# A change to a kernel

A Trainium2 kernel in raw Bass. Each change is traced through the code before it is run; then its result is given, and at the end why.

## The inputs

From the reference program:

~~~python
D_MODEL = 1024
BATCH = 1
SEQ = 2048
DEPTH = 2
D_MIX = D_MODEL
DN_HEADS = 4
DN_HEAD_K = 128
DN_HEAD_V = 128
DN_QK = DN_HEADS * DN_HEAD_K
DN_V = DN_HEADS * DN_HEAD_V
DN_CONV_DIM = 2 * DN_QK + DN_V
CONV_K = 5
DN_CHUNK = 64
N_DIR = 2
ATT_HEADS = 8
ATT_KV_HEADS = 2
ATT_HEAD_DIM = 64
ATT_Q = ATT_HEADS * ATT_HEAD_DIM
ATT_KV = ATT_KV_HEADS * ATT_HEAD_DIM
Q_BLOCK = 128
ROPE_THETA = 10000.0
GRID_W = 64
EPS = 1e-6
IN_SIZES = (DN_CONV_DIM, DN_V, N_DIR * DN_HEADS, N_DIR * DN_HEADS, ATT_Q, ATT_KV, ATT_KV, ATT_Q)
IN_COLS = sum(IN_SIZES)
kernel_name = "hybrid_deltanet_gqa_axial_encoder"
_drawn_inputs = setup_inputs
def setup_inputs(seed: int = 0) -> dict:
    key = jax.random.key(seed)
    ks = jax.random.split(key, 12)
    f32 = jnp.float32
    x = jax.random.normal(ks[0], (BATCH, SEQ, D_MODEL), f32)
    norm_w = 1.0 + 0.02 * jax.random.normal(ks[1], (DEPTH, D_MODEL), f32)
    w_in = jax.random.normal(ks[2], (DEPTH, D_MODEL, IN_COLS), f32) * D_MODEL ** -0.5
    conv_w = jax.random.normal(ks[3], (DEPTH, CONV_K, DN_CONV_DIM), f32) * CONV_K ** -0.5
    a_log = jnp.log(jax.random.uniform(ks[4], (DEPTH, N_DIR, DN_HEADS), f32, 1.0, 16.0))
    dt = jnp.exp(jax.random.uniform(ks[5], (DEPTH, N_DIR, DN_HEADS), f32, np.log(1e-3), np.log(1e-1)))
    dt_bias = dt + jnp.log(-jnp.expm1(-dt))
    dn_norm_w = 1.0 + 0.02 * jax.random.normal(ks[6], (DEPTH, DN_HEAD_V), f32)
    q_norm_w = 1.0 + 0.02 * jax.random.normal(ks[7], (DEPTH, ATT_HEAD_DIM), f32)
    k_norm_w = 1.0 + 0.02 * jax.random.normal(ks[8], (DEPTH, ATT_HEAD_DIM), f32)
    w_out = jax.random.normal(ks[9], (DEPTH, D_MIX, D_MODEL), f32) * D_MIX ** -0.5
    final_norm_w = 1.0 + 0.02 * jax.random.normal(ks[10], (D_MODEL,), f32)
    return {"x": x, "norm_w": norm_w, "w_in": w_in, "conv_w": conv_w, "a_log": a_log,
            "dt_bias": dt_bias, "dn_norm_w": dn_norm_w, "q_norm_w": q_norm_w, "k_norm_w": k_norm_w,
            "w_out": w_out, "final_norm_w": final_norm_w}
def setup_inputs(seed=0):
    import zlib
    import numpy as np
    out = dict(_drawn_inputs(seed))
    spreads = {}
    factors = {'norm_w': 3.069,
     'dn_norm_w': 4.839,
     'q_norm_w': 8.0,
     'k_norm_w': 8.0,
     'final_norm_w': 2.918}
    for name, (base, spread) in spreads.items():
        noise = np.random.default_rng([zlib.crc32(name.encode()), seed]).standard_normal(out[name].shape)
        drawn = base * np.exp(spread * noise) if base else spread * noise
        out[name] = __import__('jax').numpy.asarray(drawn.astype(out[name].dtype))
    for name, factor in factors.items():
        out[name] = (out[name] * factor).astype(out[name].dtype)
    return out
~~~

## The kernel

This version passes the check below. Parts that the changes do not touch are left out, as marked.

~~~python
from contextlib import ExitStack, contextmanager
import numpy as np
import concourse.bass as bass
from concourse import mybir
P = 128
F32 = mybir.dt.float32
F32R = mybir.dt.float32r
ALU = mybir.AluOpType
ACT = mybir.ActivationFunctionType
AX = mybir.AxisListType
SEQ = 2048
D_MODEL = 1024
# ... lines 13 to 21 left out
DN_HEADS = 4
N_DIR = 2
# ... lines 24 to 59 left out
def load_input(nc, a, c):
    with ExitStack() as stack, semaphores(nc, "x_loaded0 x_loaded1 x_stored0 x_stored1 squared summed passed") as s:
# ... lines 62 to 65 left out
        with nc.Block() as block:
            @block.sync
            def _(sp):
# ... lines 69 to 79 left out
            def _(act):
# ... lines 81 to 86 left out
            def _(dve):
# ... lines 88 to 93 left out
def token_scales(nc, a, c, when):
    with ExitStack() as stack, semaphores(nc, "sums root scale turned copied stored") as s:
# ... lines 96 to 100 left out
        with nc.Block() as block:
            @block.tensor
            def _(pe):
# ... lines 104 to 110 left out
            def _(act):
# ... lines 112 to 115 left out
            def _(dve):
# ... lines 117 to 121 left out
            def _(sp):
                sp.wait_ge(s["copied"], 1)
                sp.dma_start(a.x_scale.rearrange("(c p) -> c p", p=P), rows[:]).then_inc(s["stored"], 16)
                sp.wait_ge(s["stored"], 16)
def input_projection(nc, a, c, l):
# ... lines 127 to 130 left out
    with ExitStack() as stack, semaphores(nc, names) as s:
# ... lines 132 to 147 left out
        with nc.Block() as block:
            @block.sync
            def _(sp):
# ... lines 151 to 178 left out
            def _(pe):
# ... lines 180 to 182 left out
                for k in range(KT):
# ... lines 184 to 191 left out
                    for w, h in ((w_hi, h_hi), (w_hi, h_lo), (w_lo, h_hi)):
                        for n in range(NQ):
                            mm = nc.tensor.matmul(ps[:, n, :], w[:, 0, k, :], h[:, k, n * QB:(n + 1) * QB],
                                                  start=(k == 0 and w is w_hi and h is h_hi), stop=(k == KT - 1 and w is w_lo))
                mm.then_inc(s["proj_done"], 2)
                def tile_half(i, u, half, sums=()):
# ... lines 198 to 202 left out
                    for k in range(KT):
                        for w, h in ((w_hi, h_hi), (w_hi, h_lo), (w_lo, h_hi)):
                            if between:
                                between.pop(0)()
                            for n in range(2):
                                at = half * HALF + n * QB
                                mm = nc.tensor.matmul(
                                    ps[:, 2 * half + n, :], w[:, u, k, :], h[:, k, at:at + QB],
                                    start=(k == 0 and w is w_hi and h is h_hi), stop=(k == KT - 1 and w is w_lo))
# ... lines 212 to 237 left out
            def _(pool):
# ... lines 239 to 246 left out
            def _(act):
# ... lines 248 to 301 left out
            def _(dve):
# ... lines 303 to 378 left out
def token_inputs(nc, a, c, l):
    names = ("loaded ba_turned act_step dve_step summed g_copied turned copied stored att_root "
# ... lines 381 to 383 left out
    with ExitStack() as stack, semaphores(nc, names) as s:
# ... lines 385 to 418 left out
        with nc.Block() as block:
            @block.sync
            def _(sp):
# ... lines 422 to 432 left out
                sp.dma_start(a.b_rows.rearrange("c i t -> (c i) t"), rows[:, 0, :]).then_inc(s["stored"], 16)
                sp.wait_ge(s["copied"], 3)
                qk = a.qk_rows.rearrange("r (c p) -> (r c) p", p=P)
                sp.dma_start(qk[0:P], rows[:, 1, :]).then_inc(s["stored"], 16)
                sp.dma_start(qk[P:n_att], rows[0:n_att - P, 2, :]).then_inc(s["stored"], 16)
                sp.wait_ge(s["stored"], 48)
# ... lines 439 to 443 left out
            def _(pool):
# ... lines 445 to 449 left out
            def _(pe):
# ... lines 451 to 493 left out
            def _(act):
# ... lines 495 to 515 left out
                def store(t):
                    act.wait_ge(s["lo"], t + 1)
                    dst = a.att_q if t < N_QK - 1 else a.att_k
                    for half in range(2):
                        head = (2 * t if t < N_QK - 1 else 0) + half
                        part = slice(half * DH, (half + 1) * DH)
                        for src, at in ((hi, 0), (lo, DH)):
                            act.dma_start(dst[head, at:at + DH], src[part, t % 2, :].bitcast(F32)) \
                                .then_inc(s[f"stored{t % 2}"], 16)
                for t in range(N_QK):
                    act.wait_ge(s["scaled"], t + 1)
                    if t >= 2:
                        act.wait_ge(s[f"stored{t % 2}"], 64 * (t // 2))
# ... lines 529 to 535 left out
            def _(dve):
# ... lines 537 to 675 left out
def delta_net(nc, a, c, l):
# ... lines 677 to 682 left out
    with ExitStack() as stack, semaphores(nc, names) as s:
        b = Buffers(nc, stack, "dn")
        pair = lambda name: b.sbuf(name, [P, N_DIR, DN_HEADS, P])
# ... lines 686 to 691 left out
        dd, dt, state = (pair(n) for n in ("dd", "dt", "state"))
# ... lines 693 to 703 left out
        bank = lambda n: ps[:, n, :].rearrange("p (h t) -> p h t", h=DN_HEADS)
# ... lines 705 to 708 left out
        with nc.Block() as block:
            @block.sync
            def _(sp):
# ... lines 712 to 770 left out
                def load_blocks(tile, kind, i, loaded, stored):
                    group = sum(i >= last for _, last in GROUP_STEPS)
                    sp.wait_ge(stored, 32 * (group + 1))
# ... lines 774 to 858 left out
            def _(pe):
# ... lines 860 to 982 left out
            def _(act):
# ... lines 984 to 1056 left out
            def _(pool):
# ... lines 1058 to 1138 left out
            def _(dve):
# ... lines 1140 to 1202 left out
                    nc.vector.tensor_tensor(state[:, side], se[:, side], chain(side), ALU.add).then_inc(s[f"state{side}"], 1)
                def mean_squares(side, j):
                    n = N_DIR * (j - FIRST_VISITS) + side
                    dve.wait_ge(s["squared"], n + 1)
                    if j > FIRST_VISITS:
                        dve.wait_ge(s["inv_mean"], j - FIRST_VISITS)
                    nc.vector.tensor_reduce(mean[:, side, :], sq[:, side], AX.X, ALU.add).then_inc(s["summed"], 1)
                    dve.wait_ge(s["summed"], n + 1)
                    nc.vector.scalar_tensor_tensor(out=mean[:, side, :], in0=mean[:, side, :], scalar=1.0 / DN_D,
                                                   in1=c.q_eps[:, :, chunk_of(side, j)], op0=ALU.mult, op1=ALU.add) \
                        .then_inc(s["mean"], 1)
                def inverse_root(j):
                    dve.wait_ge(s["root"], j - FIRST_VISITS + 1)
                    if j > FIRST_VISITS:
                        dve.wait_ge(s["normed"], N_DIR * (j - FIRST_VISITS))
                    nc.vector.reciprocal(inv_mean[:], mean[:]).then_inc(s["inv_mean"], 1)
                def gate(side, j):
                    dve.wait_ge(s[f"o_turned{side}"], j - FIRST_VISITS + 1)
                    dve.wait_ge(s["z_loaded"], 32 * (j - FIRST_VISITS + 1))
                    dve.wait_ge(s["norm_loaded"], 16)
                    if j > FIRST_VISITS:
                        dve.wait_ge(s["y_stored"], 32 * (j - FIRST_VISITS))
                    nc.vector.scalar_tensor_tensor(out=ot[:, side], in0=outer(side), scalar=norm[:, 0:1], in1=z[:, side],
                                                   op0=ALU.mult, op1=ALU.mult).then_inc(s[f"gated{side}"], 1)
                done = 0
                for n in range(NC):
                    products(n)
                    if n == 6:
                        prepare_lanes(0)
                    if n == 14:
                        scale_lanes(0)
                    if n in LOCAL_COLS:
                        g, count = LOCAL_COLS[n]
                        eliminate(g, done, count)
                        done += count
                    if n == 13:
                        prepare_lanes(1)
                for side in SIDES:
                    masked_blocks(side, 0)
                for k in (1, 2, 3):
                    for side in SIDES:
                        update(side, 0, k)
                    if k == 1:
                        prepare_lanes(2)
                scale_lanes(1)
                for j in range(NC):
                    more = j + 1 < NC
                    if j > FIRST_VISITS:
                        for side in SIDES:
                            mean_squares(side, j - 1)
                    for side in SIDES:
                        remainder(side, j)
                    if j > FIRST_VISITS:
                        inverse_root(j - 1)
                    if more:
                        for side in SIDES:
                            masked_blocks(side, j + 1)
                    if j > FIRST_VISITS:
                        for side in SIDES:
                            gate(side, j - 1)
                    if more:
                        for side in SIDES:
                            update(side, j + 1, 1)
                    for side in SIDES:
                        visit(side, j)
                    if more:
                        for side in SIDES:
                            update(side, j + 1, 2)
                    for side in SIDES:
                        new_state(side, j)
                    if more:
                        for side in SIDES:
                            update(side, j + 1, 3)
                    if j in PREPARED:
                        prepare_lanes(PREPARED[j])
                    if j in SCALED:
                        scale_lanes(SCALED[j])
                for side in SIDES:
                    mean_squares(side, NC - 1)
                inverse_root(NC - 1)
# ... lines 1283 to 1289 stand in the diff
SLOTS = 4
K_ROWS = DH + NQ
FIRST_BANKS = 6
def attention(nc, a, c, l):
    names = ("max_part turned negated unit_done unit_read v_loaded const_loaded ones_set k2_ones v_high v_split "
             "scores_done exp_done hi_done lo_done pv_done o_copied o_stored0 o_stored1 k_loaded0 k_loaded1 "
             "k_start k_first0 k_first1 passed "
             + " ".join(f"q_loaded{u} q2_loaded{u}" for u in range(SLOTS)))
    NB = ATT_HEADS * NQ
    ROUNDS = NB // SLOTS
    with ExitStack() as stack, semaphores(nc, names) as s:
        b = Buffers(nc, stack, "att")
        k1 = b.sbuf("k1", [P, KV_HEADS, SEQ], F32R)
        k2 = b.sbuf("k2", [K_ROWS, KV_HEADS, SEQ], F32R)
        v = b.sbuf("v", [P, NC, KV_HEADS, DH])
        v_hi = b.sbuf("v_hi", [P, KV_HEADS, NC, DH + 1], F32R)
        v_lo = b.sbuf("v_lo", [P, KV_HEADS, NC, DH + 1], F32R)
        quarter = b.sbuf("quarter", [NQ, NQ, P])
        q1 = b.sbuf("q1", [P, SLOTS, QB], F32R)
        q2 = b.sbuf("q2", [K_ROWS, SLOTS, QB], F32R)
        probs = b.sbuf("probs", [P, 2, 2, QB])
        p_hi = b.sbuf("p_hi", [P, SLOTS, 2, QB], F32R)
        p_lo = b.sbuf("p_lo", [P, SLOTS, 2, QB], F32R)
        part = b.sbuf("part", [P, NQ, NQ])
        top = b.sbuf("top", [P, NQ])
        o = b.sbuf("o", [DH + 1, 2, QB])
        ps = b.banks()
        with nc.Block() as block:
            @block.sync
            def _(sp):
                def load_q(j, slot):
                    head = (slot % 2) * GROUP + j // 2
                    at = (j % 2 * 2 + slot // 2) * QB
                    sp.dma_start(q1[:, slot, :].bitcast(F32), a.att_q[head, :, bass.ds(at, QB)]) \
                        .then_inc(s[f"q_loaded{slot}"], 16)
                    sp.dma_start(q2[0:DH, slot, :].bitcast(F32), a.att_q[head, 0:DH, bass.ds(at, QB)]) \
                        .then_inc(s[f"q2_loaded{slot}"], 16)
                def store(j, slot):
                    head = (slot % 2) * GROUP + j // 2
                    at = (j % 2 * 2 + slot // 2) * QB
                    sp.dma_start(a.att_o[head, :, bass.ds(at, QB)], o[:, slot % 2, :]).then_inc(s[f"o_stored{slot % 2}"], 16)
                sp.dma_start(k1[0:DH, 0, 0:QB].bitcast(F32), a.att_k[0, 0:DH, 0:QB]).then_inc(s["k_start"], 16)
                sp.dma_start(k1[DH:P, 0, 0:QB].bitcast(F32), a.att_k[0, 0:DH, 0:QB]).then_inc(s["k_start"], 16)
                load_q(0, 0)
                sp.dma_start(k1[0:DH, 0, QB:SEQ].bitcast(F32), a.att_k[0, 0:DH, QB:SEQ]).then_inc(s["k_first0"], 16)
                sp.dma_start(k1[DH:P, 0, QB:SEQ].bitcast(F32), a.att_k[0, 0:DH, QB:SEQ]).then_inc(s["k_first0"], 16)
                sp.dma_start(quarter[:], a.quarter).then_inc(s["const_loaded"], 16)
                sp.dma_start(k2[0:DH, 0, :].bitcast(F32), a.att_k[0, DH:P]).then_inc(s["k_loaded0"], 16)
                sp.dma_start(k1[0:DH, 1, :].bitcast(F32), a.att_k[1, 0:DH]).then_inc(s["k_first1"], 16)
                sp.dma_start(k1[DH:P, 1, :].bitcast(F32), a.att_k[1, 0:DH]).then_inc(s["k_first1"], 16)
                load_q(0, 1)
                sp.dma_start(v[:], a.att_v).then_inc(s["v_loaded"], 16)
                sp.dma_start(k2[0:DH, 1, :].bitcast(F32), a.att_k[1, DH:P]).then_inc(s["k_loaded1"], 16)
                for slot in range(2, SLOTS):
                    load_q(0, slot)
                with sp.Fori(0, ROUNDS - 1) as j:
                    for slot in range(SLOTS):
                        wait_in_loop(sp, s, "scores_done", (j * SLOTS + slot + 1) * PAIRS)
                        load_q(j + 1, slot)
                        wait_in_loop(sp, s, "o_copied", j * SLOTS + slot + 1)
                        store(j, slot)
                for slot in range(SLOTS):
                    sp.wait_ge(s["o_copied"], NB - SLOTS + slot + 1)
                    store(ROUNDS - 1, slot)
                for kv in range(2):
                    sp.wait_ge(s[f"o_stored{kv}"], 16 * (NB // 2))
            @block.gpsimd
            def _(pool):
                nc.gpsimd.memset(v_hi[:, :, :, DH:DH + 1].bitcast(F32), 1.0).then_inc(s["ones_set"], 1)
                nc.gpsimd.memset(v_lo[:, :, :, DH:DH + 1].bitcast(F32), 0.0).then_inc(s["ones_set"], 1)
                for kv in range(KV_HEADS):
                    pool.wait_ge(s["v_high"], kv + 1)
                    nc.gpsimd.tensor_tensor(v_lo[:, kv, :, 0:DH], v[:, :, kv, :], v_hi[:, kv, :, 0:DH].bitcast(F32),
                                            ALU.subtract).then_inc(s["v_split"], 1)
            @block.tensor
            def _(pe):
                def max_unit(j, slot, u):
                    tile, keys = u // NQ, u % NQ
                    n = j * SLOTS + slot
                    if u == 0:
                        pe.wait_ge(s[f"q_loaded{slot}"], 16 * j + 16)
                    pe.wait_ge(s["unit_read"], n * N_UNITS + u + 1)
                    nc.tensor.matmul(ps[:, 4 + u % 2, :], q1[:, slot, tile * P:(tile + 1) * P],
                                     k1[:, slot % 2, keys * QB:(keys + 1) * QB], start=True, stop=True) \
                        .then_inc(s["unit_done"], 1)
                def first_unit(u):
                    keys, tile = u // NQ, u % NQ
                    if u >= FIRST_BANKS:
                        pe.wait_ge(s["unit_read"], 2 + u - FIRST_BANKS + 1)
                    nc.tensor.matmul(ps[:, u % FIRST_BANKS, :], q1[:, 0, tile * P:(tile + 1) * P],
                                     k1[:, 0, keys * QB:(keys + 1) * QB], start=True, stop=True) \
                        .then_inc(s["unit_done"], 1)
                def turn_max(j, slot):
                    pe.wait_ge(s["max_part"], j * SLOTS + slot + 1)
                    nc.tensor.transpose(ps[0:NQ, 7, 0:P], top[:], c.ident[:]).then_inc(s["turned"], 1)
                def scores(j, slot, pair):
                    pe.wait_ge(s["exp_done"], (j * SLOTS + slot) * PAIRS + pair + 1)
                    if pair == 0:
                        pe.wait_ge(s[f"q2_loaded{slot}"], 16 * j + 16)
                        pe.wait_ge(s["negated"], j * SLOTS + slot + 1)
                    for m in range(2):
                        keys = slice((2 * pair + m) * P, (2 * pair + m + 1) * P)
                        out = ps[:, 2 * (pair % 2) + m, :]
                        nc.tensor.matmul(out, k1[:, slot % 2, keys], q1[:, slot, :], start=True, stop=False)
                        mm = nc.tensor.matmul(out, k2[:, slot % 2, keys], q2[:, slot, :], start=False, stop=True)
                    mm.then_inc(s["scores_done"], 1)
                def values(j, slot, pair, first=False):
                    n = j * SLOTS + slot
                    pe.wait_ge(s["lo_done"], n * PAIRS + pair + 1 + 2)
                    if pair == 0:
                        pe.wait_ge(s["o_copied"], n)
                        if first:
                            pe.wait_ge(s["v_split"], KV_HEADS)
                            pe.wait_ge(s["ones_set"], 2)
                    kv, at = slot % 2, pair % SLOTS
                    for m in range(2):
                        tile = 2 * pair + m
                        for part_v, part_p in ((v_hi, p_hi), (v_hi, p_lo), (v_lo, p_hi)):
                            opens = tile == 0 and part_v is v_hi and part_p is p_hi
# ... lines 1409 to 1431 stand in the diff
                for u in range(N_UNITS):
                    if u == NQ:
                        pe.wait_ge(s["k_first0"], 32)
                    first_unit(u)
                turn_max(0, 0)
# ... lines 1437 to 1454 stand in the diff
            def _(act):
                act.wait_ge(s["v_loaded"], 16)
                for kv in range(KV_HEADS):
                    nc.scalar.activation(v_hi[:, kv, :, 0:DH], v[:, :, kv, :], ACT.Copy).then_inc(s["v_high"], 1)
                with act.Fori(0, ROUNDS) as j:
                    for g in range(SLOTS * PAIRS):
                        n, pair = j * SLOTS + g // PAIRS, g % PAIRS
                        act.wait_ge(s["scores_done"], n * PAIRS + pair + 1)
                        act.wait_ge(s["lo_done"], n * PAIRS + pair + 1)
                        nc.scalar.activation(probs[:, pair % 2], ps[:, 2 * (pair % 2):2 * (pair % 2) + 2, :], ACT.Exp,
                                             scale=SCALE).then_inc(s["exp_done"], 1)
                        act.wait_ge(s["exp_done"], n * PAIRS + pair + 1 + 2)
                        act.wait_ge(s["pv_done"], n * PAIRS + pair + 1)
# ... lines 1468 to 1476 stand in the diff
                    dve.wait_ge(s["unit_read"], n * N_UNITS + N_UNITS + 2)
                    dve.wait_ge(s["turned"], n)
                    nc.vector.tensor_reduce(top[:], part[:], AX.X, ALU.max).then_inc(s["max_part"], 1)
                def minus_max(slot, n):
                    dve.wait_ge(s["turned"], n + 1)
                    turned = ps[0:NQ, 7, 0:P].unsqueeze(1).broadcast_to([NQ, NQ, P])
                    nc.vector.tensor_tensor(q2[DH:K_ROWS, slot, :].rearrange("r (t q) -> r t q", q=P), turned, quarter[:],
                                            ALU.mult).then_inc(s["negated"], 1)
                def low_part(n, pair):
                    dve.wait_ge(s["hi_done"], n * PAIRS + pair + 1)
                    dve.wait_ge(s["pv_done"], n * PAIRS + pair + 1)
                    nc.vector.tensor_tensor(p_lo[:, pair % SLOTS], probs[:, pair % 2], p_hi[:, pair % SLOTS].bitcast(F32),
                                            ALU.subtract).then_inc(s["lo_done"], 1)
                def output(n, kv, before):
# ... lines 1491 to 1512 stand in the diff
                dve.sem_inc(s["pv_done"], SLOTS)
                nc.vector.memset(k2[DH:K_ROWS, :, :].bitcast(F32), 1.0).then_inc(s["k2_ones"], 1)
                for u in range(N_UNITS):
                    keys, tile = u // NQ, u % NQ
                    dve.wait_ge(s["unit_done"], u + 1)
                    nc.vector.tensor_reduce(part[:, tile, keys:keys + 1], ps[:, u % FIRST_BANKS, :], AX.X, ALU.max) \
                        .then_inc(s["unit_read"], 1)
# ... lines 1520 to 1534 stand in the diff
    names = ("w_loaded0 w_loaded1 scaled gated y_hi y_lo w_hi w_lo proj_done psum_free squared summed "
             "xr_loaded0 xr_loaded1 x_stored0 x_stored1 passed "
             "den_loaded den_done den_stored "
             + " ".join(f"tile_loaded{k}" for k in range(KT)))
    with ExitStack() as stack, semaphores(nc, names) as s:
        b = Buffers(nc, stack, "out")
        y_hi = b.sbuf("y_hi", [P, KT, SEQ], F32R)
        y_lo = b.sbuf("y_lo", [P, KT, SEQ], F32R)
        w_raw = b.sbuf("w_raw", [P, 2, KT * P])
        w_hi = b.sbuf("w_hi", [P, 2, KT, P], F32R)
        w_lo = b.sbuf("w_lo", [P, 2, KT, P], F32R)
        x = b.sbuf("x", [P, 3, SEQ])
        den = b.sbuf("den", [P, P])
        den_inv = b.sbuf("den_inv", [P, P])
        acc = c.sq_acc
        ps = b.banks()
        with nc.Block() as block:
            @block.sync
            def _(sp):
                def load_delta(k):
                    if k >= 3:
                        sp.wait_ge(s["y_lo"], k - 2)
                    sp.dma_start(x[:, k % 3, :], a.dn_o[k]).then_inc(s[f"tile_loaded{k}"], 16)
                def load_gate(k):
                    sp.dma_start(y_lo[:, k, :].bitcast(F32), a.proj[T_Z + k]).then_inc(s[f"tile_loaded{k}"], 16)
                def load_denominators(k):
                    for half in range(2):
                        h = 2 * (k - DN_HEADS) + half
                        part = slice(half * DH, (half + 1) * DH)
                        sp.dma_start(y_hi[part, k, :].bitcast(F32), a.den_rows[h].partition_broadcast(DH)) \
                            .then_inc(s[f"tile_loaded{k}"], 16)
                def load_outputs(k):
                    sp.wait_ge(s["y_lo"], k - 2)
                    for half in range(2):
                        h = 2 * (k - DN_HEADS) + half
                        sp.dma_start(x[half * DH:(half + 1) * DH, k % 3, :], a.att_o[h, 0:DH]).then_inc(s[f"tile_loaded{k}"], 16)
                load_delta(0)
                for u in range(2):
                    sp.dma_start(w_raw[:, u, :], a.w_out[l, u]).then_inc(s[f"w_loaded{u}"], 16)
                for h in range(ATT_HEADS):
                    sp.dma_start(den[h * NC:(h + 1) * NC, :], a.att_o[h, DH].rearrange("(c p) -> c p", p=P)) \
                        .then_inc(s["den_loaded"], 16)
                load_delta(1)
                load_delta(2)
                load_gate(DN_HEADS)
                sp.wait_ge(s["den_done"], 1)
                sp.dma_start(a.den_rows.rearrange("h (c p) -> (h c) p", p=P), den_inv[:]).then_inc(s["den_stored"], 16)
                load_delta(3)
                sp.wait_ge(s["den_stored"], 16)
                for k in range(DN_HEADS, KT):
                    load_denominators(k)
                    load_outputs(k)
                    if k + 1 < KT:
                        load_gate(k + 1)
                for u in range(2):
                    sp.wait_ge(s["w_lo"], u + 1)
                    sp.dma_start(w_raw[:, u, :], a.w_out[l, 2 + u]).then_inc(s[f"w_loaded{u}"], 16)
                sp.wait_ge(s["y_lo"], KT)
                with sp.Fori(0, KT // 2) as i:
                    for u in range(2):
                        wait_in_loop(sp, s, f"x_stored{u}", 16 * i)
                        wait_in_loop(sp, s, "squared", i * 2)
                        sp.dma_start(x[:, u, :], a.x_res[i * 2 + u]).then_inc(s[f"xr_loaded{u}"], 16)
                    for u in range(2):
                        wait_in_loop(sp, s, "psum_free", 2 * (i * 2 + u) + 6)
                        sp.dma_start(a.x_res[i * 2 + u], x[:, u, :]).then_inc(s[f"x_stored{u}"], 16)
                        wait_in_loop(sp, s, "w_lo", i * 2 + u + 3)
                        at = (i * 2 + u + 4) % KT
                        sp.dma_start(w_raw[:, u, :], a.w_out[l, at]).then_inc(s[f"w_loaded{u}"], 16)
                for u in range(2):
                    sp.wait_ge(s[f"x_stored{u}"], 16 * (KT // 2))
                    sp.wait_ge(s[f"w_loaded{u}"], 16 * (KT // 2 + 2))
            @block.tensor
            def _(pe):
                pe.wait_ge(s["w_lo"], 2)
                for k in range(KT):
                    pe.wait_ge(s["y_lo"], k + 1)
                    for u in range(2):
                        for w, y in ((w_hi, y_hi), (w_hi, y_lo), (w_lo, y_hi)):
                            for n in range(NQ):
                                mm = nc.tensor.matmul(ps[:, NQ * u + n, :], w[:, u, k, :], y[:, k, n * QB:(n + 1) * QB],
                                                      start=(k == 0 and w is w_hi and y is y_hi),
                                                      stop=(k == KT - 1 and w is w_lo))
                        if k == KT - 1:
                            mm.then_inc(s["proj_done"], 2)
                with pe.Fori(1, KT // 2) as i:
                    for u in range(2):
                        t = i * 2 + u
                        pe.wait_ge(s["w_lo"], t + 1)
                        for half in range(2):
                            pe.wait_ge(s["psum_free"], 2 * t + half + 1)
                            for k in range(KT):
                                for w, y in ((w_hi, y_hi), (w_hi, y_lo), (w_lo, y_hi)):
                                    for n in range(2):
                                        at = half * HALF + n * QB
                                        mm = nc.tensor.matmul(
                                            ps[:, NQ * u + 2 * half + n, :], w[:, u, k, :], y[:, k, at:at + QB],
                                            start=(k == 0 and w is w_hi and y is y_hi), stop=(k == KT - 1 and w is w_lo))
                            mm.then_inc(s["proj_done"], 1)
            @block.gpsimd
            def _(pool):
                pool.sem_inc(s["psum_free"], 4)
            @block.scalar
            def _(act):
# ... lines 1639 to 1658 left out
            def _(dve):
# ... lines 1660 to 1701 left out
def finish(nc, a, c):
    with ExitStack() as stack, semaphores(nc, "const_loaded x_loaded0 x_loaded1 normed stored0 stored1 passed") as s:
# ... lines 1704 to 1707 left out
        with nc.Block() as block:
            @block.sync
            def _(sp):
                sp.dma_start(w[:], a.norm_w[DEPTH]).then_inc(s["const_loaded"], 16)
                sp.dma_start(r[:], a.x_scale.partition_broadcast(P)).then_inc(s["const_loaded"], 16)
                for k in range(KT):
                    if k >= 2:
                        sp.wait_ge(s[f"stored{k % 2}"], 16 * (k // 2))
                    sp.dma_start(x[:, k % 2, :], a.x_res[k]).then_inc(s[f"x_loaded{k % 2}"], 16)
            @block.vector
            def _(dve):
# ... lines 1719 to 1724 left out
            def _(act):
                for k in range(KT):
                    act.wait_ge(s["normed"], k + 1)
                    act.dma_start(a.out[k], x[:, k % 2, :]).then_inc(s[f"stored{k % 2}"], 16)
                for u in range(2):
                    act.wait_ge(s[f"stored{u}"], 16 * (KT // 2))
# ... lines 1731 to 1764 left out
def build(nc, a):
# ... lines 1766 to 1772 left out
    with ExitStack() as stack:
# ... lines 1774 to 1782 left out
        with semaphores(nc, "loaded set_up") as s:
            with nc.Block() as block:
                @block.sync
                def _(sp):
# ... lines 1787 to 1791 left out
                def _(dve):
# ... lines 1793 to 1854 left out
~~~

## The check

Each version is built for the chip and then run in the instruction-level simulator with its race detector on. The run must end, and the outputs must be finite and agree with the reference within bounds. A version can fail by a data race, a semaphore race, a deadlock, NaN or inf, wrong values, a read of memory that it has not written, or a refusal by the build. The simulator fills memory that was never written with NaN and refuses most reads of bytes that still belong to an earlier tile.

## Change 1, to the kernel above

~~~diff
--- before.py
+++ after.py
@@ -1283,7 +1283,10 @@
                 for side in SIDES:
                     gate(side, NC - 1)
 N_UNITS = NC
-MAX_PLAN = [3, 3, 3, 3, 2, 2, 0, 0]
+STEADY_UNITS = [[(1, 4 + 2 * p), (1, 5 + 2 * p)] for p in range(6)] + [[(2, 0), (2, 1)], [(2, 2), (2, 3)]]
+OPENING_UNITS = [[(1, 3 * p + m) for m in range(3)] for p in range(4)] + [[(1, 12), (1, 13)], [(1, 14), (1, 15)]] + STEADY_UNITS[6:]
+NO_UNITS = [[]] * 8
+LAST_UNITS = {2: STEADY_UNITS[:6] + [[], []], 3: NO_UNITS}
 PAIRS = NC // 2
 MAX_DONE = 5
 LAG = 2
@@ -1409,23 +1412,19 @@
                             mm = nc.tensor.matmul(ps[0:DH + 1, 6, :], part_v[:, kv, tile, :], part_p[:, at, m, :],
                                                   start=opens, stop=(tile == NC - 1 and part_v is v_lo))
                     mm.then_inc(s["pv_done"], 1)
-                def one_block(j, slot, before, after):
-                    u = 0
+                def one_block(j, slot, before, units):
                     for pair in range(PAIRS):
-                        units = MAX_PLAN[pair] if after else 0
                         scores(j, slot, pair)
-                        for _ in range((units + 1) // 2):
-                            max_unit(*after, u)
-                            u += 1
+                        for ahead, u in units[pair][:(len(units[pair]) + 1) // 2]:
+                            max_unit(j + (slot + ahead) // SLOTS, (slot + ahead) % SLOTS, u)
                         if pair >= LAG:
                             values(j, slot, pair - LAG, not before)
                         elif before:
                             values(*before, PAIRS + pair - LAG)
-                        if pair == MAX_DONE + 1 and after:
-                            turn_max(*after)
-                        for _ in range(units // 2):
-                            max_unit(*after, u)
-                            u += 1
+                        if pair == MAX_DONE + 1 and units is not NO_UNITS:
+                            turn_max(j + (slot + 1) // SLOTS, (slot + 1) % SLOTS)
+                        for ahead, u in units[pair][(len(units[pair]) + 1) // 2:]:
+                            max_unit(j + (slot + ahead) // SLOTS, (slot + ahead) % SLOTS, u)
                 pe.sem_inc(s["exp_done"], 2)
                 pe.wait_ge(s["k_start"], 32)
                 pe.wait_ge(s["q_loaded0"], 16)
@@ -1437,18 +1436,18 @@
                 pe.wait_ge(s["k2_ones"], 1)
                 pe.wait_ge(s["k_loaded0"], 16)
                 pe.wait_ge(s["k_first1"], 32)
-                one_block(0, 0, None, (0, 1))
+                one_block(0, 0, None, OPENING_UNITS)
                 pe.wait_ge(s["k_loaded1"], 16)
                 for slot in range(1, SLOTS):
-                    one_block(0, slot, (0, slot - 1), (slot // (SLOTS - 1), (slot + 1) % SLOTS))
+                    one_block(0, slot, (0, slot - 1), STEADY_UNITS)
                 with pe.Fori(1, ROUNDS - 1) as j:
-                    one_block(j, 0, (j - 1, SLOTS - 1), (j, 1))
+                    one_block(j, 0, (j - 1, SLOTS - 1), STEADY_UNITS)
                     for slot in range(1, SLOTS):
-                        one_block(j, slot, (j, slot - 1), (j + slot // (SLOTS - 1), (slot + 1) % SLOTS))
+                        one_block(j, slot, (j, slot - 1), STEADY_UNITS)
                 j = ROUNDS - 1
-                one_block(j, 0, (j - 1, SLOTS - 1), (j, 1))
+                one_block(j, 0, (j - 1, SLOTS - 1), STEADY_UNITS)
                 for slot in range(1, SLOTS):
-                    one_block(j, slot, (j, slot - 1), (j, slot + 1) if slot < SLOTS - 1 else None)
+                    one_block(j, slot, (j, slot - 1), LAST_UNITS.get(slot, STEADY_UNITS))
                 for pair in range(PAIRS - LAG, PAIRS):
                     values(j, SLOTS - 1, pair)
             @block.scalar
@@ -1468,9 +1467,11 @@
                         nc.scalar.activation(p_hi[:, pair % SLOTS], probs[:, pair % 2], ACT.Copy).then_inc(s["hi_done"], 1)
             @block.vector
             def _(dve):
-                def read_units(n, units, u):
-                    for w in range(u, u + units):
-                        dve.wait_ge(s["unit_done"], n * N_UNITS + w + 1)
+                def read_units(n, units):
+                    for ahead, w in units:
+                        dve.wait_ge(s["unit_done"], (n + ahead) * N_UNITS + w + 1)
+                        if w == 0:
+                            dve.wait_ge(s["max_part"], n + ahead)
                         nc.vector.tensor_reduce(part[:, w // NQ, w % NQ:w % NQ + 1], ps[:, 4 + w % 2, :], AX.X, ALU.max) \
                             .then_inc(s["unit_read"], 1)
                 def all_maxima(n):
@@ -1491,22 +1492,19 @@
                     dve.wait_ge(s["pv_done"], n * PAIRS + PAIRS + SLOTS)
                     dve.wait_ge(s[f"o_stored{kv}"], before)
                     nc.vector.tensor_copy(o[:, kv, :], ps[0:DH + 1, 6, :]).then_inc(s["o_copied"], 1)
-                def one_block(n, slot, stored, after):
-                    u = 0
+                def one_block(n, slot, stored, units):
                     for pair in range(PAIRS):
-                        units = MAX_PLAN[pair] if after else 0
-                        read_units(n + 1, (units + 1) // 2, u)
+                        read_units(n, units[pair][:(len(units[pair]) + 1) // 2])
                         if pair > 0:
                             low_part(n, pair - 1)
                         elif stored is not None:
                             low_part(n - 1, PAIRS - 1)
-                        read_units(n + 1, units // 2, u + (units + 1) // 2)
-                        u += units
+                        read_units(n, units[pair][(len(units[pair]) + 1) // 2:])
                         if pair == LAG - 1 and stored is not None:
                             output(n - 1, (slot + 1) % 2, stored)
-                        if pair == MAX_DONE and after:
+                        if pair == MAX_DONE and units is not NO_UNITS:
                             all_maxima(n + 1)
-                        if pair == MAX_DONE + 1 and after:
+                        if pair == MAX_DONE + 1 and units is not NO_UNITS:
                             minus_max((slot + 1) % SLOTS, n + 1)
                 dve.sem_inc(s["unit_read"], 2)
                 dve.sem_inc(s["lo_done"], 2)
@@ -1520,15 +1518,15 @@
                 all_maxima(0)
                 dve.wait_ge(s["const_loaded"], 16)
                 minus_max(0, 0)
-                one_block(0, 0, None, True)
+                one_block(0, 0, None, OPENING_UNITS)
                 for slot in range(1, SLOTS):
-                    one_block(slot, slot, 16 * ((slot - 1) // 2), True)
+                    one_block(slot, slot, 16 * ((slot - 1) // 2), STEADY_UNITS)
                 with dve.Fori(1, ROUNDS - 1) as j:
                     for slot in range(SLOTS):
-                        one_block(j * SLOTS + slot, slot, j * (16 * SLOTS // 2) + 16 * ((slot - 1) // 2), True)
+                        one_block(j * SLOTS + slot, slot, j * (16 * SLOTS // 2) + 16 * ((slot - 1) // 2), STEADY_UNITS)
                 for slot in range(SLOTS):
                     n = NB - SLOTS + slot
-                    one_block(n, slot, 16 * ((n - 1) // 2), slot < SLOTS - 1)
+                    one_block(n, slot, 16 * ((n - 1) // 2), LAST_UNITS.get(slot, STEADY_UNITS))
                 low_part(NB - 1, PAIRS - 1)
                 output(NB - 1, 1, 16 * (NB // 2 - 1))
 def output_projection(nc, a, c, l):
~~~

### Trace

**1. Diff, hunk by hunk.**
- Constants: `MAX_PLAN` gives way to lists of `(ahead, u)` per pair. `STEADY_UNITS` holds units 4..15 of the next block in pairs 0..5 and units 0..3 of the block after it in pairs 6, 7. `OPENING_UNITS`, `NO_UNITS` and `LAST_UNITS` are variants.
- PE `one_block`: touches `max_unit` (banks 4/5, `q1`, `k1`, `unit_read`, `unit_done`, `q_loaded`) and `turn_max` (bank 7, `top`).
- PE calls: the list replaces the `after` tuple.
- DVE `read_units`: block is `n + ahead`; new wait on `max_part` at `w == 0`; writes `part`.
- DVE `one_block` and calls: same lists; `all_maxima` and `minus_max` are conditioned on `units is not NO_UNITS`.

**2. Is each unit issued exactly once, in order?** NB = 8·4 = 32 and ROUNDS = 8. Block 0's 16 units come from `first_unit`. Opening block 0 issues 3+3+3+3+2+2 = units 0..15 of block 1, then 0..3 of block 2. Block 1, steady, issues 4..15 of block 2, then 0..3 of block 3. A middle block n=17 gives 4..15 of 18 and 0..3 of 19. The last round has n=28 and n=29 steady, so block 29 issues 0..3 of block 31. `LAST_UNITS[2]` gives 4..15 of 31 and nothing for 32; n=30 therefore completes block 31. n=31 is empty. The global sequence 16m+u is contiguous, and PE and DVE use the same lists with the same `(len+1)//2` split. Units match one to one.

**3. Slot and round arithmetic.** `j + (slot + ahead) // SLOTS, (slot + ahead) % SLOTS`: slot 2 with ahead 2 is (j+1, 0); slot 3 with ahead 2 is (j+1, 1); slot 1 with ahead 2 is (j, 3). `n = j * SLOTS + slot` inside `max_unit` then equals block n+2. DVE uses `(n + ahead) * N_UNITS + w + 1`, the same block. `turn_max` uses ahead 1: slot 3 goes to (j+1, 0), as needed.

**4. Is `q1` loaded early enough two blocks ahead?** The `u == 0` unit waits `q_loaded{slot}` at `16 * j + 16`. In block 0 pair 6, block 2 needs `q_loaded2` ≥ 16, supplied by `load_q(0, 2)`, issued before the SP loop. In (j, 2) pair 6 the need is (j+1, 0). SP issues that after `scores_done` for block (j, 0), behind `o_copied` of (j-1, 3), which is produced in block (j, 0) pair 1. In (j, 3) pair 6 the need is (j+1, 1): SP needs scores of (j, 1) and `o_copied` of (j, 0), both from block (j, 1) or earlier. For (j+1, 0) pair 6 the need is (j+1, 2): SP waits for (j, 2) scores and `o_copied` of (j, 1). For (j+1, 1) the need is (j+1, 3): (j, 3) scores and `o_copied` of (j, 2), long past. SP's last trip loads round 7, the largest index asked. No cycle runs through SP.

Could a load overwrite `q1` still to be read? The load of (j+1, slot) follows `scores_done` of (j, slot). PE issued that block's max units before those scores, and the Trainium skill's TensorE page says matmuls complete in program order. Units 1..15 follow unit 0's wait on PE. This closes.

**5. Is `k1` ready?** Block 2 uses `k1[:, 0]`, block 1 and 3 `k1[:, 1]`. Before block 0 PE has waited `k_start`, `k_first0` and `k_first1` at 32. Closed.

**6. Banks 4 and 5.** Unit u of block m waits `unit_read` ≥ 16m+u+1. The semaphore starts at 2, so 16m+u-1 reads have completed, meaning every unit up to the one two earlier. Unit 0 of block m follows unit 15 of m-1: bank 4 after bank 5, and the bank alternates across the boundary. The first handoff: block 1 unit 0 needs 17, fifteen reads; the `first_unit` user of bank 4 is unit 10, already read; unit 5's bank was unit 11. DVE reads wait `unit_done` of their own unit, so TensorE and VectorE never share a bank at once. Scores use banks 0..3, transposes 7, values 6, none newly shared.

**7. Does the early write of `part` overtake `all_maxima`?** This is the new hazard: units 0..3 of block n+2 write `part[:, 0, 0:4]` in pairs 6 and 7, after `all_maxima(n + 1)` in pair 5 read `part`. Program order on VectorE is not enough by itself. At `w == 0` the code waits `max_part` ≥ n+2. `all_maxima(0)` raises it to 1, so `all_maxima(n + 1)` raises it to n+2 exactly. For the opening, (1, 0) waits for 1, set by `all_maxima(0)`. Units 1..15 follow the wait in the same queue. Closed by `dve.wait_ge(s["max_part"], n + ahead)`.

In the other direction, `all_maxima(n + 1)` waits `unit_read` ≥ (n+1)·16+18 = 16(n+2)+2. After pair 5 the count is 2 plus all units through block n+1: exactly 16(n+2)+2. The early units come later in DVE order, so they cannot stand in for missing ones. At n=0: 34 = 2+32. At n=30: 514 = 2+512. RAW is closed.

**8. Is `top` safe, and bank 7?** `all_maxima(n + 1)` waits `turned` ≥ n+1, so the transpose of block n has read `top`. PE's transpose of n+1 into bank 7 follows `negated` ≥ n+1, which `scores(j, slot, 0)` waited, so `minus_max` of block n has finished reading it. Closed.

**9. Deadlock around pairs 5 to 7?** PE pair 6: scores 6; unit (2,0), needing 16(n+2)-1 reads, i.e. DVE pair 5's first half; values 4, needing `low_part` 4 from DVE pair 5; `turn_max`, needing `all_maxima` from DVE pair 5; then (2,1). DVE pair 5 needs units 14, 15, issued in PE pair 5, and `hi_done` for pair 4. It depends on nothing in PE pair 6.

DVE pair 6: read (2,0); `low_part` 5; read (2,1); `minus_max`, needing `turned`. PE has `turn_max` ahead of (2,1), and (2,1) asks 16(n+2) reads, met in pair 5. PE pair 7: (2,2) needs (2,0) read; values 5 need `low_part` 5; (2,3) needs (2,1) read. All are DVE pair 6 or earlier. DVE pair 7 reads (2,2), does `low_part` 6, reads (2,3).

**10. Across the block boundary.** PE pair 0: `negated` for n+1 came in DVE pair 6; (1,4) needs units through 2 read, done in DVE pair 7; values 6 of the old block need `low_part` 6, same pair; (1,5) needs unit 3 read. DVE pair 0: read (1,4), `low_part` 7, read (1,5). Pair 1: PE (1,6), values 7, (1,7); DVE reads (1,6), `low_part` 0, reads (1,7), then `output`, which needs values 7. PE pair 2 values 0 wait `o_copied`, supplied there. `low_part(n, 0)` asks only 8n+1-4 value groups, through pair 4 of the old block. No cycle.

**11. The last blocks.** n=30: pairs 6, 7 are empty, yet the list is not `NO_UNITS`, so `all_maxima(31)`, `turn_max(7, 3)` and `minus_max(3, 31)` run on both engines. n=31: `LAST_UNITS[3]` is the same object as `NO_UNITS`, so the identity test skips them on both sides. Empty slices issue nothing. `STEADY_UNITS[:6] + [[], []]` has eight entries.

**12. Semaphores and operands.** `max_part` and `unit_read` are raised by DVE alone, `unit_done` by PE alone; the new wait is on DVE's own increments, with no clear visible. No new instruction operand or buffer appears; `n + ahead` in the loops is the same kind of expression as `n + 1` was. How many registers the builder gives such expressions is not stated.

**13. Weighing.** No fault was met. Counts, banks, loads and the pair 5 to 7 handshakes all close. The riskiest new access is the write of `part` for block n+2 behind `all_maxima(n + 1)`, closed by the `max_part` wait of step 7. The forecast is a pass, with a small remainder for the builder's handling of the loop expressions.

Verdict before the run: it passes the check (chance of passing: 92 in 100).

### Result

The version passed the check. It also gave the right result on a Trainium2 chip.

## Why change 1 passed

A near version failed with a data race:

~~~text
PsumBankConflict: PSUM bank conflict (core 0): PE WRITE(att_banks) and the earlier DVE READ(att_banks) both use PSUM bank 5, partitions 0-31, and nothing orders them: the earlier instruction is DVE instruction #693 and engine PE is only synchronized with DVE instructions through #692.
Prior Instruction I-10535 : DVE TensorReduce wait:S[unit_done]>=18 out=[dt.float32@att_sb_part_set+1:[[16, 128], [1, 1]]] in=[dt.float32@att_banks_set+2560:[[4096, 128], [1, 512]]] op=AluOpType.max axis=AxisListType.X  update:S[unit_read]++1
[cut]
~~~

From that version to this one:

~~~diff
--- before.py
+++ after.py
@@ -1416,5 +1416,5 @@
                     for pair in range(PAIRS):
                         scores(j, slot, pair)
-                        for ahead, u in units[pair][0::2]:
+                        for ahead, u in units[pair][:(len(units[pair]) + 1) // 2]:
                             max_unit(j + (slot + ahead) // SLOTS, (slot + ahead) % SLOTS, u)
                         if pair >= LAG:
@@ -1424,5 +1424,5 @@
                         if pair == MAX_DONE + 1 and units is not NO_UNITS:
                             turn_max(j + (slot + 1) // SLOTS, (slot + 1) % SLOTS)
-                        for ahead, u in units[pair][1::2]:
+                        for ahead, u in units[pair][(len(units[pair]) + 1) // 2:]:
                             max_unit(j + (slot + ahead) // SLOTS, (slot + ahead) % SLOTS, u)
                 pe.sem_inc(s["exp_done"], 2)
@@ -1495,10 +1495,10 @@
                 def one_block(n, slot, stored, units):
                     for pair in range(PAIRS):
-                        read_units(n, units[pair][0::2])
+                        read_units(n, units[pair][:(len(units[pair]) + 1) // 2])
                         if pair > 0:
                             low_part(n, pair - 1)
                         elif stored is not None:
                             low_part(n - 1, PAIRS - 1)
-                        read_units(n, units[pair][1::2])
+                        read_units(n, units[pair][(len(units[pair]) + 1) // 2:])
                         if pair == LAG - 1 and stored is not None:
                             output(n - 1, (slot + 1) % 2, stored)
~~~

The weakest point is the reuse of banks 4 and 5 by `ps[:, 4 + u % 2, :]`. The guard `pe.wait_ge(s["unit_read"], n * N_UNITS + u + 1)` only counts reads. With two seeded, unit u of block 1 starts after 16+u-1 reads. That names the read of the bank's previous user only if units run in ascending order. The split at `(len(units[pair]) + 1) // 2` keeps that order: a triple runs 0, 1, then 2.

The near version's `[0::2]` and `[1::2]` turn the opening triple into 0, 2, 1 on both engines. The message's read, `unit_done]>=18` into `part` element 1 from offset 2560, is unit 1 of block 1 in bank 5 (5·512). Unit 3, first in the next pair, waits for 20, or 18 reads: sixteen plus those of units 0 and 2. That matches "only synchronized with DVE instructions through #692", with unit 1's read as #693. The PE instruction is cut from the message; unit 3 is the likely one. Pairs of two units come out the same under both slicings.

The deciding rule, that a count stands for a unit only in ascending order, comes from the code. That one bank and quadrant must not be shared comes from the Trainium skill's PSUM page, and the message agrees.

The trace in hindsight. The forecast was right. Steps 2 and 6 decided it: the sequence 16m+u is contiguous with the same split on both engines, so 16m+u-1 reads cover every unit up to two earlier. Step 7 closed the early write of `part` with `max_part` at n+2, and its totals 34 and 514 recount. The builder's handling of loop expressions, left open in steps 12 and 13, is settled by the pass. The chip result is separate evidence that the version ran correctly there; no chip result is shown for the near version.

To carry over. When a change regroups work whose buffer reuse is guarded by a counting semaphore, list the issue order within each group, odd-sized ones first, and check that the count still names the read of the same bank's previous user.
